# A change to a kernel

A Trainium2 kernel in Tile. Each change is traced through the code before it is run; then its result is given, and at the end why.

## The inputs

From the reference program:

~~~python
D_MODEL = 2048
BATCH = 1
SEQ = 256
DEPTH = 1
N_MIXERS = 4
MEM_LEN = 256
RMS_EPS = 1e-6
NEG = -1e30
BIG = 1e30
SSD_EXPAND = 2
SSD_D_INNER = SSD_EXPAND * D_MODEL
SSD_HEAD_DIM = 64
SSD_N_HEADS = SSD_D_INNER // SSD_HEAD_DIM
SSD_N_GROUPS = 8
SSD_HPG = SSD_N_HEADS // SSD_N_GROUPS
SSD_D_STATE = 128
SSD_CONV = 4
SSD_CHUNK = 128
SSD_CONV_DIM = SSD_D_INNER + 2 * SSD_N_GROUPS * SSD_D_STATE
SSD_IN_DIM = SSD_D_INNER + SSD_CONV_DIM + SSD_N_HEADS
NSA_HEAD_DIM = 128
NSA_N_HEADS = D_MODEL // NSA_HEAD_DIM
NSA_KV_GROUPS = 4
NSA_HPG = NSA_N_HEADS // NSA_KV_GROUPS
NSA_KV_DIM = NSA_KV_GROUPS * NSA_HEAD_DIM
NSA_CMP_BLOCK = 32
NSA_CMP_STRIDE = 16
NSA_CMP_HIDDEN = 256
NSA_SLC_BLOCK = 64
NSA_TOPK = 16
NSA_N_LOCAL = 2
NSA_WINDOW = 512
NSA_Q_BLOCK = 64
NSA_WIN_Q_BLOCK = 128
NSA_IN_DIM = NSA_N_HEADS * NSA_HEAD_DIM + 6 * NSA_KV_DIM + 3 * NSA_N_HEADS
SGU_CHUNK = 128
SGU_WIDTH = 2 * D_MODEL
SGU_GROUPS = 8
SGU_GROUP_DIM = SGU_WIDTH // SGU_GROUPS
XA_HEADS = 4
~~~

The reference program's inputs, by name, type and shape:

~~~text
x: float32 [1, 256, 2048]
mem: float32 [1, 256, 2048]
norm_pre: float32 [1, 3, 2048]
norm_post: float32 [1, 3, 2048]
norm_mem: float32 [1, 2048]
ssd_w_in: float32 [1, 2048, 10304]
ssd_conv_w: float32 [1, 4, 6144]
ssd_conv_b: float32 [1, 6144]
ssd_dt_bias: float32 [1, 64]
ssd_a_log: float32 [1, 64]
ssd_d: float32 [1, 64]
ssd_norm_g: float32 [1, 4096]
ssd_w_out: float32 [1, 4096, 2048]
nsa_w_in: float32 [0, 2048, 5168]
nsa_cmp_pos: float32 [0, 2, 32, 128]
nsa_cmp_w1: float32 [0, 2, 4096, 256]
nsa_cmp_w2: float32 [0, 2, 256, 128]
nsa_w_out: float32 [0, 2048, 2048]
sgu_w_in: float32 [0, 2048, 8192]
sgu_b_in: float32 [0, 8192]
sgu_ln_g: float32 [0, 4096]
sgu_w_spatial: float32 [0, 8, 128, 128]
sgu_b_spatial: float32 [0, 8, 128]
sgu_w_out: float32 [0, 4096, 2048]
pool_w_in: float32 [0, 2048, 2048]
pool_w_group: float32 [0, 4, 512, 512]
pool_scale: float32 [0, 4, 512]
pool_w_out: float32 [0, 2048, 2048]
xa_w_q: float32 [1, 2048, 512]
xa_w_kv: float32 [1, 2048, 1024]
xa_w_o: float32 [1, 512, 2048]
ffn_w_up: float32 [1, 2048, 11264]
ffn_conv_w: float32 [1, 3, 11264]
ffn_conv_b: float32 [1, 11264]
ffn_w_down: float32 [1, 5632, 2048]
~~~

## The kernel

This version passes the check below.

~~~python
from contextlib import ExitStack
import concourse.bass as bass
import concourse.tile as tile
from concourse import mybir
from concourse._compat import with_exitstack
F32 = mybir.dt.float32
FR = mybir.dt.float32r
I32 = mybir.dt.int32
AF = mybir.ActivationFunctionType
OP = mybir.AluOpType
T = 256
DM = 2048
KD = DM // 128
DI = 4096
NH = 64
NG = 8
NP = DI // 128
XH = 4
FH = 5632
NF = FH // 128
EPS = 1e-6
SETS = ((0, 15), (15, 30), (30, 44))
GS = 16
PV = {}
_o = 0
for _n, _w in (("pre", 3 * KD), ("post", 3 * KD), ("gmem", KD), ("cw", 48 * 4), ("cb", 48), ("ng", NP),
               ("dsk", NP), ("fw", 2 * NF * 3), ("fb", 2 * NF), ("dtb", 1)):
    PV[_n] = _o
    _o += _w
PVN = _o
RAW_BUFS, SPLIT_BUFS = 3, 5
class Slot:
    def __init__(self):
        self.lanes, self.pe, self.early, self.late, self.tail, self.opener = [], {}, [], [], [], None
@with_exitstack
def hybrid_layer_kernel(ctx, tc, xT, memT, pvd, alog, w_dt, w_in, w_kv, w_q, w_out, w_o, w_up, w_dn, out):
    nc = tc.nc
    V, S, P, PE = nc.vector, nc.scalar, nc.gpsimd, nc.tensor
    consts = ctx.enter_context(tc.tile_pool(name="consts", bufs=1))
    rawp = ctx.enter_context(tc.tile_pool(name="raw", bufs=RAW_BUFS))
    splitp = ctx.enter_context(tc.tile_pool(name="split", bufs=SPLIT_BUFS))
    psum = ctx.enter_context(tc.tile_pool(name="psum", bufs=1, space=bass.MemoryType.PSUM))
    dram = ctx.enter_context(tc.tile_pool(name="dram", bufs=1, space=bass.MemoryType.DRAM))
    ctx.enter_context(tc.manual_schedule())
    pv = consts.tile([128, PVN], F32, name="pv")
    H = consts.tile([128, KD, 2 * T], FR, name="H")
    G = consts.tile([128, GS, 2 * T], FR, name="G")
    m = consts.tile([128, KD, T], F32, name="m")
    jp = consts.tile([128, 128], I32, name="jp")
    ident = consts.tile([128, 128], F32, name="ident")
    tri = consts.tile([128, 128], F32, name="tri")
    after = consts.tile([128, 128], F32, name="after")
    fold = consts.tile([128, 64], F32, name="fold")
    ones = consts.tile([128, 1], F32, name="ones")
    mhalf = consts.tile([128, 2], F32, name="mhalf")
    ry = consts.tile([128, 2], F32, name="ry")
    def col(name, j):
        return pv[:, PV[name] + j:PV[name] + j + 1]
    chunks, hi_t, lo_t, raw_t = [], {}, {}, {}
    state = {"dma": 0, "hi": 0, "lo": 0, "limit": 0}
    def issue_dma(c):
        src, n = chunks[c][:2]
        raw_t[c] = rawp.tile([128, 2048], F32, name="raw")
        nc.sync.dma_start(raw_t[c][:, :n], src)
    def dma_upto(c):
        while state["dma"] < min(c, len(chunks)):
            issue_dma(state["dma"])
            state["dma"] += 1
    def span(c, h):
        return h * 1024, min(chunks[c][1], (h + 1) * 1024)
    def split_hi(c, h):
        kind = chunks[c][2]
        if kind == "dt":
            if h == 0:
                hi = splitp.tile([128, 1024], FR, name="hi")
                lo = splitp.tile([128, 1024], FR, name="lo")
                hi_t[c, 0], lo_t[c, 0] = hi, lo
                r = raw_t[c][:, :1024].rearrange("p (k n) -> p k n", n=64)
                for t, q in ((hi, 0), (lo, 8)):
                    S.activation(t.rearrange("p (k a n) -> p k a n", a=2, n=64)[:, :, 0], r[:, q:q + 8], AF.Copy)
            return
        a, b = span(c, h)
        hi_t[c, h] = splitp.tile([128, 1024], FR, name="hi")
        S.activation(hi_t[c, h][:, :b - a], raw_t[c][:, a:b], AF.Copy)
    def split_lo(c, h):
        kind = chunks[c][2]
        if kind == "dt":
            if h == 0:
                r = raw_t[c][:, :1024].rearrange("p (k n) -> p k n", n=64)
                for t, q in ((hi_t[c, 0], 0), (lo_t[c, 0], 8)):
                    t4 = t.rearrange("p (k a n) -> p k a n", a=2, n=64)
                    V.tensor_tensor(t4[:, :, 1], r[:, q:q + 8], t4[:, :, 0].bitcast(F32), op=OP.subtract)
            return
        a, b = span(c, h)
        lo_t[c, h] = splitp.tile([128, 1024], FR, name="lo")
        V.tensor_tensor(lo_t[c, h][:, :b - a], raw_t[c][:, a:b], hi_t[c, h][:, :b - a].bitcast(F32),
                        op=OP.subtract)
    def hi_upto(e):
        while state["hi"] < min(e, 2 * len(chunks)):
            c, h = divmod(state["hi"], 2)
            dma_upto(c + 1)
            split_hi(c, h)
            state["hi"] += 1
    def split_upto(e):
        while state["lo"] < min(e, 2 * len(chunks)):
            c, h = divmod(state["lo"], 2)
            hi_upto(state["lo"] + 1)
            split_lo(c, h)
            state["lo"] += 1
            if h == 1:
                dma_upto(c + 1 + RAW_BUFS)
    def fill():
        if state["lo"] < state["hi"]:
            split_upto(state["lo"] + 1)
        hi_upto(min(state["hi"] + 1, state["limit"]))
        step()
    bg = []
    def step(n=1):
        while bg and n:
            if next(bg[0], bg) is bg:
                bg.pop(0)
            else:
                n -= 1
    def run(fn, *args):
        g = fn(*args)
        if hasattr(g, "__next__"):
            for _ in g:
                fill()
    def w_part(c, k, which):
        h, k = divmod(k, 8)
        return (hi_t if which == 0 else lo_t)[c, h][:, k * 128:(k + 1) * 128]
    slots = []
    def new_chunk(src, n, kind="w"):
        chunks.append((src, n, kind))
        return len(chunks) - 1
    def slot():
        slots.append(Slot())
        return len(slots) - 1
    hooked = {}
    def sl(i):
        return hooked.setdefault(i, Slot())
    def add_block(src, n, mov, post, lane_of=None):
        s = slot() if lane_of is None else lane_of
        c = new_chunk(src, n)
        slots[s].lanes.append((c, 0, mov, post, None))
        return s
    def mm3(ps, whi, wlo, xhi, xlo, start, stop):
        PE.matmul(ps, whi, xhi, start=start, stop=False)
        PE.matmul(ps, whi, xlo, start=False, stop=False)
        PE.matmul(ps, wlo, xhi, start=False, stop=stop)
    def hilo(dst, src, scale=None):
        hi, lo = dst
        if scale is None:
            S.activation(hi, src, AF.Copy)
            yield
            V.tensor_tensor(lo, src, hi.bitcast(F32), op=OP.subtract)
        else:
            S.activation(hi, src, AF.Copy, scale=scale)
            yield
            V.scalar_tensor_tensor(lo, src, scale, hi.bitcast(F32), op0=OP.mult, op1=OP.subtract)
    def now(g):
        for _ in g:
            pass
    def halves(t):
        return t[:, 0:T], t[:, T:2 * T]
    class Norm:
        def __init__(self, pool, dim, prior=None, keep=None, name="rb"):
            self.pool, self.dim, self.prior, self.keep, self.name, self.n = pool, dim, prior, keep, name, 0
        def add(self, sq, eng=None, last=False):
            if self.n == 0:
                self.accs = [sq]
            elif last:
                self.accs.append(sq)
            else:
                (eng or V).tensor_tensor(self.accs[0], self.accs[0], sq, op=OP.add)
            self.n += 1
        def split(self):
            self.accs = [self.accs[0][:, 0], self.accs[0][:, 1]]
        def pe_add(self, sq, last):
            if self.n == 0:
                self.pss = [psum.tile([128, 512], F32, name="ms", bufs=2) for _ in range(2)]
            for t in range(2):
                PE.matmul(self.pss[t][:, 0:1], sq[:, t * 128:(t + 1) * 128], ones, start=(self.n == 0), stop=last)
            self.n += 1
        def pe1(self):
            ps = psum.tile([128, 512], F32, name="ms", bufs=2)
            self.pss = [ps, ps[:, 1:]]
            for t in range(2):
                for i, a in enumerate(self.accs):
                    PE.matmul(ps[:, t:t + 1], a[:, t * 128:(t + 1) * 128], ones, start=(i == 0),
                              stop=(i == len(self.accs) - 1))
            self.root()
        def root(self):
            v = self.pool.tile([128, 2], F32, name="nv", bufs=2)
            r = self.keep if self.keep is not None else self.pool.tile([128, 2], F32, name="nr", bufs=2)
            for t in range(2):
                V.tensor_scalar(v[:, t:t + 1], self.pss[t][:, 0:1], 1.0 / self.dim, EPS if self.prior is None else None,
                                op0=OP.mult, **({"op1": OP.add} if self.prior is None else {}))
            if self.prior is not None:
                q = self.prior
                V.tensor_tensor(v, v, q, op=OP.mult)
                V.tensor_tensor(v, v, q, op=OP.mult)
                V.tensor_scalar(v, v, EPS, None, op0=OP.add)
            P.tensor_tensor(r, v, mhalf, op=OP.pow)
            if self.prior is not None:
                P.tensor_tensor(r, r, self.prior, op=OP.mult)
            self.r = r
        def pe2(self, copy=True):
            ps = psum.tile([128, 512], F32, name="ms", bufs=2)
            for t in range(2):
                PE.transpose(ps[:, t * 128:(t + 1) * 128], self.r[:, t:t + 1].to_broadcast([128, 128]), ident)
            self.wide = ps[:, :T]
            if copy:
                self.rbc = self.pool.tile([128, T], F32, name=self.name, bufs=1 if self.name != "rb" else 2)
                V.tensor_copy(self.rbc, ps[:, :T])
    nc.scalar.dma_start(pv, pvd)
    P.iota(jp, pattern=[[1, 128]], base=0, channel_multiplier=-1)
    V.memset(ones, 1.0)
    V.memset(mhalf, -0.5)
    def make_consts():
        V.tensor_scalar(ident, jp, 0.0, None, op0=OP.is_equal)
        V.tensor_scalar(tri, jp, 0.0, None, op0=OP.is_ge)
        V.tensor_scalar(after, jp, 0.0, None, op0=OP.is_lt)
        V.tensor_tensor(fold, ident[:, 0:64], ident[:, 64:128], op=OP.add)
    phA = ExitStack()
    wA = phA.enter_context(tc.tile_pool(name="wA", bufs=1))
    B = {}
    movG = [G[:, k] for k in range(GS)]
    movH = [H[:, k] for k in range(KD)]
    x_norm = Norm(wA, DM, name="rx")
    def load_t(dst, src, j):
        nc.sync.dma_start(dst[:, 4 * j:4 * j + 4], src[:, 4 * j:4 * j + 4])
    def pair(k, t=None):
        return (m if t is None else t)[:, 2 * k:2 * k + 2]
    def x_sq(j):
        sq = wA.tile([128, 2, T], F32, name="rows", bufs=3)
        S.activation(sq, pair(j), AF.Square)
        for k in range(2 * j, 2 * j + 2):
            V.tensor_scalar(m[:, k], m[:, k], col("pre", k), None, op0=OP.mult)
        for k in range(2):
            x_norm.pe_add(sq[:, k], j == KD // 2 - 1 and k == 1)
    def x_h(j):
        def fn():
            V.tensor_tensor(pair(j), pair(j), wide(x_norm.rbc), op=OP.mult)
            now(hilo((pair(j, H)[:, :, 0:T], pair(j, H)[:, :, T:]), pair(j)))
        return fn
    def wide(rbc):
        return rbc[:, None, :].to_broadcast([128, 2, T])
    dtt = wA.tile([128, 2, NH], F32, name="dtt", bufs=1)
    acs = wA.tile([128, 2, NH], F32, name="acs", bufs=1)
    nrem = wA.tile([128, NH], F32, name="rem", bufs=1)
    nega = wA.tile([128, NH], F32, name="nega", bufs=1)
    rows_d = dram.tile([NH, T], F32, name="rows_d")
    def dt_mm(c):
        def fn(ps, k):
            w = (hi_t if k < 8 else lo_t)[c, 0][:, (k % 8) * 128:(k % 8 + 1) * 128]
            PE.matmul(ps[:, :T], w, H[:, k, 0:T], start=(k == 0), stop=False)
            PE.matmul(ps[:, :T], w, H[:, k, T:], start=False, stop=(k == KD - 1))
        return fn
    def dt_post(ps):
        t = wA.tile([128, T], F32, name="u", bufs=3)
        S.activation(t, ps[:, :T], AF.Identity, bias=col("dtb", 0))
        B["dtT"] = t
    def dt2():
        ps = psum.tile([128, 512], F32, name="ms", bufs=2)
        for t in range(2):
            PE.matmul(ps[:, t * NH:(t + 1) * NH], B["dtT"][:, t * 128:(t + 1) * 128], fold, start=True, stop=True)
        n = 2 * NH
        w = wA.tile([128, 768], F32, name="D", bufs=2)
        x, a, e, z, z2, p = (w[:, i * n:(i + 1) * n] for i in range(6))
        S.activation(x, ps[:, :n], AF.Copy)
        S.activation(nega, nega, AF.Exp)
        yield
        V.scalar_tensor_tensor(a, x, -1.0, x, op0=OP.mult, op1=OP.min)
        S.activation(e, a, AF.Exp)
        yield
        V.tensor_scalar(a, e, 2.0, None, op0=OP.add)
        V.reciprocal(p, a)
        yield
        V.tensor_tensor(z, e, p, op=OP.mult)
        V.tensor_tensor(z2, z, z, op=OP.mult)
        yield
        V.tensor_scalar(p, z2, 2.0 / 15, None, op0=OP.mult)
        for i in (13, 11, 9, 7, 5, 3):
            V.scalar_tensor_tensor(p, p, 2.0 / i, z2, op0=OP.add, op1=OP.mult)
        V.scalar_tensor_tensor(p, p, 2.0, z, op0=OP.add, op1=OP.mult)
        yield
        dt = dtt.rearrange("p a b -> p (a b)")
        V.scalar_tensor_tensor(dt, x, 0.0, p, op0=OP.max, op1=OP.add)
        B["a"] = a
        for t in range(2):
            V.scalar_tensor_tensor(a[:, t * NH:(t + 1) * NH], dtt[:, t], -1.0, nega, op0=OP.mult, op1=OP.mult)
    def dt3():
        a = B["a"]
        ps = psum.tile([128, 512], F32, name="ms", bufs=2)
        for t in range(2):
            PE.matmul(ps[:, t * NH:(t + 1) * NH], tri, a[:, t * NH:(t + 1) * NH], start=True, stop=True)
        PE.matmul(ps[:, 2 * NH:3 * NH], after, a[:, :NH], start=True, stop=True)
        V.tensor_copy(acs.rearrange("p a b -> p (a b)"), ps[:, :2 * NH])
        S.activation(nrem, ps[:, 2 * NH:3 * NH], AF.Copy, scale=-1.0)
    def dt4():
        ps = psum.tile([128, 512], F32, name="ms", bufs=2)
        for t in range(2):
            PE.transpose(ps[0:64, t * 128:(t + 1) * 128], acs[:, t], ident)
        r = wA.tile([64, T], F32, name="rowt", bufs=1)
        S.activation(r, ps[0:64, :T], AF.Copy)
        nc.sync.dma_start(rows_d, r)
    ssd_norm = Norm(wA, DI, keep=ry)
    def conv(ps, blk, dst):
        u = wA.tile([128, T], F32, name="u", bufs=3)
        w = PV["cw"] + 4 * blk
        S.activation(u, ps[:, :T], AF.Identity, bias=col("cb", blk), scale=pv[:, w + 3:w + 4])
        yield
        for j in (2, 1, 0):
            d = 3 - j
            V.scalar_tensor_tensor(u[:, d:], ps[:, :T - d], pv[:, w + j:w + j + 1], u[:, d:],
                                   op0=OP.mult, op1=OP.add)
        S.activation(dst, u, AF.Silu)
    def bc_post(which, blk):
        def post(ps):
            t = wA.tile([128, T], F32, name="xsT", bufs=2)
            yield from conv(ps, blk, t)
            yield
            d = wA.tile([128, 2 * T], FR, name=which, bufs=1)
            yield from hilo(halves(d), t)
            B[which] = d
        return post
    def cb_mm(g):
        def fn():
            ps = psum.tile([128, 512], F32, name="ms", bufs=2)
            b, c = B["BT"], B["CT"]
            for st, (o, l0) in enumerate(((0, 0), (256, 128))):
                bh, bl = b[:, st * 128:(st + 1) * 128], b[:, T + st * 128:T + (st + 1) * 128]
                mm3(ps[:, o:o + T - l0], bh, bl, c[:, l0:T], c[:, T + l0:], True, True)
            cb = wA.tile([128, 3, 2, 128], F32, name="cbm", bufs=2)
            p3 = ps[:, :384].rearrange("p (a b) -> p a b", b=128)
            for h in range(2):
                V.tensor_tensor(cb[:, 0:3:2, h], p3[:, 0:3:2], tri[:, None, :].to_broadcast([128, 2, 128]), op=OP.mult)
                S.activation(cb[:, 1, h], p3[:, 1], AF.Copy)
            B["cb", g] = cb
        return fn
    def load_rows(i):
        def fn():
            r = wA.tile([128, 2, T], F32, name="rows", bufs=3)
            src = rows_d[2 * i:2 * i + 2]
            nc.sync.dma_start(r, bass.AP(tensor=src.tensor, offset=src.offset, ap=[[0, 128], [T, 2], [1, T]]))
            B["rows", i] = r
        return fn
    def decay(i):
        def fn():
            r = B.pop(("rows", i))
            d = wA.tile([128, 768], F32, name="D", bufs=2)
            d4 = d.rearrange("p (a h l) -> p a h l", a=3, h=2)
            for h in range(2):
                j = 2 * i + h
                S.activation(d4[:, 0, h], r[:, h, 0:128], AF.Relu, bias=acs[:, 0, j:j + 1], scale=-1.0)
                S.activation(d4[:, 1, h], r[:, h, 128:], AF.Relu, bias=nrem[:, j:j + 1], scale=-1.0)
                S.activation(d4[:, 2, h], r[:, h, 128:], AF.Relu, bias=acs[:, 1, j:j + 1], scale=-1.0)
            S.activation(d, d, AF.Exp, scale=-1.0)
            B["D", i] = d
        return fn
    def mk_m(i):
        def fn():
            d = B.pop(("D", i))
            cb = B["cb", i // 4].rearrange("p a h l -> p (a h l)")
            V.tensor_tensor(d, d, cb, op=OP.mult)
            mh = wA.tile([128, 768], FR, name="Mh", bufs=1)
            ml = wA.tile([128, 768], FR, name="Ml", bufs=1)
            yield from hilo((mh, ml), d)
            B["M", i] = (mh, ml)
        return fn
    def xs_post(i):
        def post(ps):
            t = wA.tile([128, T], F32, name="xsT", bufs=2)
            yield from conv(ps, i, t)
            B["xsT", i] = t
        return post
    def xs_tr(i):
        def fn():
            t = B["xsT", i]
            ps = psum.tile([128, 512], F32, name="pt", bufs=1)
            for j in range(2):
                PE.transpose(ps[:, j * 128:(j + 1) * 128], t[:, j * 128:(j + 1) * 128], ident)
            B["pt", i] = ps
        return fn
    def xdt(i):
        def fn():
            ps = B.pop(("pt", i))
            f = wA.tile([128, T], F32, name="xd", bufs=1)
            V.tensor_tensor(f.rearrange("p (a h c) -> p a h c", a=2, h=2),
                            ps[:, :T].rearrange("p (a h c) -> p a h c", a=2, h=2),
                            dtt[:, :, 2 * i:2 * i + 2, None].to_broadcast([128, 2, 2, 64]), op=OP.mult)
            d = wA.tile([128, 2 * T], FR, name="xdr", bufs=1)
            yield from hilo(halves(d), f)
            B["xd", i] = d
        return fn
    def y_mm(i):
        def fn():
            mh, ml = B.pop(("M", i))
            d = B.pop(("xd", i))
            ps = psum.tile([128, 512], F32, name="py", bufs=1)
            mm3(ps[:, :], d[:, 0:128], d[:, 256:384], mh[:, 0:512], ml[:, 0:512], True, False)
            mm3(ps[:, 256:512], d[:, 128:256], d[:, 384:512], mh[:, 512:768], ml[:, 512:768], False, True)
            B["y", i] = ps
        return fn
    def z_post(i):
        def post(ps):
            t = wA.tile([128, T], F32, name="sz", bufs=2)
            S.activation(t, ps[:, :T], AF.Silu)
            B["sz", i] = t
        return post
    def y_post(i):
        def fn():
            y = B.pop(("y", i)).rearrange("p (a h l) -> p a h l", a=2, h=2)
            x = B.pop(("xsT", i)).rearrange("p (a l) -> p a l", a=2)
            sz = B.pop(("sz", i))
            t = wA.tile([128, T], F32, name="yt", bufs=1)
            t3 = t.rearrange("p (a l) -> p a l", a=2)
            for h in range(2):
                q = slice(64 * h, 64 * h + 64)
                V.scalar_tensor_tensor(t3[q], x[q], pv[q, PV["dsk"] + i:PV["dsk"] + i + 1], y[q, :, h],
                                       op0=OP.mult, op1=OP.add)
            V.tensor_tensor(t, t, sz, op=OP.mult)
            yield from hilo(halves(G[:, i % GS]), t, col("ng", i))
            sq = wA.tile([128, T], F32, name="sqy", bufs=2)
            S.activation(sq, t, AF.Square)
            yield
            ssd_norm.add(sq)
        return fn
    def hook(s, kind, fn, k=None):
        x = sl(s)
        if kind == "pe":
            x.pe.setdefault(k, []).append(fn)
        else:
            getattr(x, kind).append(fn)
    order = []
    for g in range(NG):
        order += [("C", g), ("B", g)]
        if g == 0:
            order.append(("dt", 0))
        if g == NG // 2:
            order += [("wo", j) for j in range(KD)]
        for i in range(4 * g, 4 * g + 4):
            order += [("x", i), ("z", i)]
    order += [("wo2", j) for j in range(KD)]
    def wout_post(half, j):
        def post(ps):
            if half == 0:
                S.activation(m[:, j], ps[:, :T], AF.Copy)
                return
            V.tensor_tensor(m[:, j], ps[:, :T], m[:, j], op=OP.add)
            for jj in (() if j < 2 else (0, 1, 2) if j == 2 else (j,)):
                sq = B["wB"].tile([128, T], F32, name="sqB" if jj else "accB", bufs=2 if jj else 1)
                S.activation(sq, m[:, jj], AF.Square)
                S.activation(m[:, jj], m[:, jj], AF.Copy, scale=col("post", jj))
                yield
                B["n1"].add(sq, last=jj == KD - 1)
        return post
    pos = {}
    for kind, i in order:
        pos[kind, i] = 0 if kind in ("B", "dt") and i == 0 else slot()
    def lane(s, src, n, mov, post):
        c = new_chunk(src, n)
        slots[s].lanes.append((c, 0, mov, post, None))
    blk_no = 0
    for kind, i in order:
        s = pos[kind, i]
        if kind in ("C", "B"):
            blk = 32 + (8 if kind == "C" else 0) + i
            lane(s, w_in[blk_no], 2048, movH, bc_post(kind + "T", blk))
            blk_no += 1
            if kind == "B":
                hook(s + 2, "pe", cb_mm(i), 2)
        elif kind == "dt":
            c_dt = new_chunk(w_dt, 1024, "dt")
            slots[s].lanes.append((c_dt, 0, movH, dt_post, dt_mm(c_dt)))
            hook(s + 1, "pe", dt2, 8)
            hook(s + 2, "pe", dt3, 4)
            hook(s + 2, "pe", dt4, 11)
        elif kind == "x":
            lane(s, w_in[blk_no], 2048, movH, xs_post(i))
            blk_no += 1
            d = 2 if i < 2 else 0
            if i % 2 == 0:
                r = s + 2 if i == 0 else s - 1
                hook(r, "early", load_rows(i))
                hook(r, "early", load_rows(i + 1))
                hook(s + 1 + d, "early", decay(i))
                hook(s + 1 + d, "early", decay(i + 1))
            if i < 2:
                hook(s + 2, "pe", xs_tr(i), 4 if i == 0 else 12)
                hook(s + 2, "late", xdt(i))
                hook(s + 3 if i == 0 else s + 2, "late", mk_m(i))
                hook(s + 4 if i == 0 else s + 3, "pe", y_mm(i), 6 if i == 0 else 10)
                hook(s + 4 if i == 0 else s + 3, "late", y_post(i))
            elif i < NP - 1:
                hook(s + 2, "early", mk_m(i))
                hook(s + 2, "pe", xs_tr(i), 4)
                hook(s + 2, "late", xdt(i))
                hook(s + 3, "pe", y_mm(i), 6)
                hook(s + 3, "late", y_post(i))
            else:
                hook(s + 1, "pe", xs_tr(i), 14)
                hook(s + 1, "late", mk_m(i))
                hook(s + 1, "late", xdt(i))
                hook(s + 2, "pe", y_mm(i), 6)
                hook(s + 2, "pe", y_post(i), 7)
        elif kind == "z":
            lane(s, w_in[blk_no], 2048, movH, z_post(i))
            blk_no += 1
        else:
            half = 0 if kind == "wo" else 1
            lane(s, w_out[half * KD + i], 2048, movG, wout_post(half, i))
    w2_0 = pos["wo2", 0]
    def open_b():
        phA.close()
        wB = B["wB"] = ctx.enter_context(tc.tile_pool(name="wB", bufs=1))
        B["x"] = wB.tile([128, KD, T], F32, name="x", bufs=1)
        B["n1"] = Norm(wB, DM, prior=ry)
        B["nm"] = Norm(wB, DM, name="rmem")
        B["K"] = B["o"] = wB.tile([128, XH, 2 * T], FR, name="KT", bufs=1)
        B["V"] = wB.tile([128, XH, 2, 2, 128], FR, name="Vt", bufs=1)
        for j in range(4):
            load_t(B["x"], memT, j)
        bg.append(mem_job())
    def mem_job():
        wB = B["wB"]
        for j in range(KD // 2):
            x = pair(j, B["x"])
            for k in range(2):
                yield from hilo(halves(H[:, 2 * j + k]), x[:, k], col("gmem", 2 * j + k))
            sq = wB.tile([128, 2, T], F32, name="sq2" if j else "acc2", bufs=2 if j else 1)
            S.activation(sq, x, AF.Square)
            yield
            B["nm"].add(sq)
            if j % 2:
                load_t(B["x"], xT, j // 2)
        B["nm"].split()
    open_slot = w2_0 + 2
    hook(open_slot, "pe", ssd_norm.pe1, 0)
    sl(open_slot).opener = open_b
    hook(w2_0 + KD - 1, "late", lambda: step(10 ** 6))
    def res_pair(j, rbc, gpre, dst):
        wB = B["wB"]
        x = pair(j, B["x"])
        V.tensor_tensor(pair(j), pair(j), wide(rbc), op=OP.mult)
        V.tensor_tensor(x, x, pair(j), op=OP.add)
        his = [hilo(halves(dst[:, 2 * j + k]), x[:, k], col("pre", gpre * KD + 2 * j + k)) for k in range(2)]
        for h in his:
            next(h)
        sq = wB.tile([128, 2, T], F32, name="acc2" if j == 0 else "sq2", bufs=2 if j else 1)
        S.activation(sq, x, AF.Square)
        yield
        for h in his:
            now(h)
        return sq
    def v_post(h):
        def post(ps):
            wB = B["wB"]
            t = wB.tile([128, T], F32, name="ev", bufs=2)
            V.tensor_tensor(t, ps[:, :T], B["nm"].rbc, op=OP.mult)
            B["vT", h] = t
        return post
    def k_post(h):
        def post(ps):
            t = B["wB"].tile([128, T], F32, name="ev", bufs=2)
            V.tensor_tensor(t, ps[:, :T], B["nm"].rbc, op=OP.mult)
            yield from hilo(halves(B["K"][:, h]), t)
        return post
    def v_tr(h):
        def fn():
            t = B.pop(("vT", h))
            ps = psum.tile([128, 512], F32, name="pt", bufs=1)
            for j in range(2):
                PE.transpose(ps[:, j * 128:(j + 1) * 128], t[:, j * 128:(j + 1) * 128], ident)
            p3 = ps[:, :T].rearrange("p (a b) -> p a b", b=128)
            yield from hilo((B["V"][:, h, 0], B["V"][:, h, 1]), p3)
        return fn
    def q_post(h):
        def post(ps):
            wB = B["wB"]
            t = wB.tile([128, T], F32, name="ev", bufs=2)
            V.tensor_tensor(t, ps[:, :T], B["n2"].rbc, op=OP.mult)
            q = wB.tile([128, 2 * T], FR, name="q", bufs=1)
            yield from hilo(halves(q), t)
            B["q", h] = q
        return post
    SC = 128 ** -0.5
    def s_mm(h):
        def fn():
            q = B.pop(("q", h))
            ps = psum.tile([128, 512], F32, name="py", bufs=1)
            for t in range(2):
                mm3(ps[:, t * T:(t + 1) * T], q[:, t * 128:(t + 1) * 128], q[:, T + t * 128:T + (t + 1) * 128],
                    B["K"][:, h, 0:T], B["K"][:, h, T:], True, True)
            B["s", h] = ps
        return fn
    def smax(h):
        def fn():
            wB = B["wB"]
            s3 = B.pop(("s", h)).rearrange("p (t k) -> p t k", t=2)
            mx = wB.tile([128, 2], F32, name="mx", bufs=2)
            sm = wB.tile([128, 2], F32, name="sm", bufs=2)
            yield
            V.tensor_reduce(mx, s3, axis=mybir.AxisListType.X, op=OP.max)
            V.tensor_scalar(mx, mx, -SC, None, op0=OP.mult)
            p = wB.tile([128, 2, T], F32, name="p", bufs=1)
            for t in range(2):
                S.activation(p[:, t], s3[:, t], AF.Exp, bias=mx[:, t:t + 1], scale=SC, accum_out=sm[:, t:t + 1])
            yield
            V.reciprocal(sm, sm)
            for t in range(2):
                V.tensor_scalar(p[:, t], p[:, t], sm[:, t:t + 1], None, op0=OP.mult)
            B["p", h] = p
        return fn
    def p_tr(h):
        def fn():
            p = B.pop(("p", h))
            wB = B["wB"]
            ps = psum.tile([128, 512], F32, name="ms", bufs=2)
            for mt in range(2):
                for t in range(2):
                    PE.transpose(ps[:, mt * T + t * 128:mt * T + (t + 1) * 128], p[:, t, mt * 128:(mt + 1) * 128],
                                 ident)
            pt = wB.tile([128, 2, 2 * T], FR, name="pT", bufs=1)
            yield from hilo((pt[:, 0], pt[:, 1]), ps)
            B["pT", h] = pt
        return fn
    def o_mm(h):
        def fn():
            pt = B.pop(("pT", h))
            v = B["V"]
            ps = psum.tile([128, 512], F32, name="pt", bufs=1)
            for mt in range(2):
                mm3(ps[:, :T], v[:, h, 0, mt], v[:, h, 1, mt], pt[:, 0, mt * T:(mt + 1) * T],
                    pt[:, 1, mt * T:(mt + 1) * T], mt == 0, mt == 1)
            B["op", h] = ps
        return fn
    def o_post(h):
        def fn():
            yield from hilo(halves(B["o"][:, h]), B.pop(("op", h))[:, :T])
        return fn
    at = {}
    for kind, h in (("k", 0), ("k", 1), ("k", 2), ("k", 3), ("v", 0), ("v", 1), ("q", 0), ("q", 1), ("q", 2), ("v", 2),
                    ("q", 3), ("v", 3)):
        if kind == "k":
            at[kind, h] = add_block(w_kv[h], 2048, movH, k_post(h))
        elif kind == "v":
            at[kind, h] = add_block(w_kv[XH + h], 2048, movH, v_post(h))
        else:
            at[kind, h] = add_block(w_q[h], 2048, movG, q_post(h))
    s_k0, s_q0, s_wo = at["k", 0], at["q", 0], at["v", 3] + 1
    hook(s_k0, "pe", lambda: B["nm"].pe1(), 2)
    hook(s_k0, "pe", lambda: B["n1"].pe1(), 6)
    hook(s_k0, "pe", lambda: B["nm"].pe2(), 7)
    hook(s_k0, "pe", lambda: B["n1"].pe2(), 12)
    def res1():
        B["n2"] = Norm(B["wB"], DM)
        for j in range(KD // 2):
            sq = yield from res_pair(j, B["n1"].rbc, 1, G)
            B["n2"].add(sq)
        B["n2"].split()
    hook(s_k0, "late", lambda: bg.append(res1()))
    for s in range(s_k0, s_q0 - 1):
        hook(s, "late", lambda: step(4))
    hook(s_q0, "early", lambda: step(10 ** 6))
    hook(s_q0, "pe", lambda: B["n2"].pe1(), 12)
    hook(s_q0, "pe", lambda: B["n2"].pe2(), 16)
    for h in range(XH):
        s = at["q", h]
        hook(s + 1, "pe", s_mm(h), 6)
        hook(s + 1, "late", smax(h))
        if h < XH - 1:
            hook(s + 2, "pe", p_tr(h), 8)
            hook(s + 3, "pe", o_mm(h), 4)
            hook(s + 3, "pe", o_post(h), 5)
        else:
            hook(s + 1, "tail", p_tr(h))
    for h in range(XH):
        hook(at["v", h] + 1, "pe", v_tr(h), 2)
    hook(s_wo, "pe", o_mm(XH - 1), 6)
    hook(s_wo, "pe", o_post(XH - 1), 7)
    def wo_post(j):
        def post(ps):
            wB = B["wB"]
            sq = wB.tile([128, T], F32, name="accB" if j == 0 else "sqB", bufs=2 if j else 1)
            if j == 0:
                B["n3"] = Norm(wB, DM)
            S.activation(sq, ps[:, :T], AF.Square)
            S.activation(m[:, j], ps[:, :T], AF.Copy, scale=col("post", KD + j))
            yield
            B["n3"].add(sq, last=j == KD - 1)
        return post
    class MovO:
        def __getitem__(self, k):
            return B["o"][:, k]
        def __len__(self):
            return XH
    for j in range(KD):
        if j % 4 == 0:
            c = new_chunk(w_o[j // 4], 2048)
        s = s_wo if 0 < j < 4 else slot()
        slots[s].lanes.append((c, 4 * (j % 4), MovO(), wo_post(j), None))
    def fconv(ps, blk, dst_name, silu):
        wB = B["wB"]
        t = wB.tile([128, T], F32, name="ev", bufs=2)
        V.tensor_tensor(t, ps[:, :T], B["n4"].rbc, op=OP.mult)
        u = wB.tile([128, T], F32, name="fu", bufs=2)
        w = PV["fw"] + 3 * blk
        S.activation(u, t, AF.Identity, bias=col("fb", blk), scale=pv[:, w + 2:w + 3])
        yield
        for j in (1, 0):
            d = 2 - j
            V.scalar_tensor_tensor(u[:, d:], t[:, :T - d], pv[:, w + j:w + j + 1], u[:, d:],
                                   op0=OP.mult, op1=OP.add)
        if silu:
            s = wB.tile([128, T], F32, name="sg", bufs=2)
            S.activation(s, u, AF.Silu)
            return s
        return u
    def gate_post(f):
        def post(ps):
            B["gate", f] = yield from fconv(ps, f, "sg", True)
        return post
    def val_post(f):
        def post(ps):
            u = yield from fconv(ps, NF + f, "uv", False)
            V.tensor_tensor(u, u, B.pop(("gate", f)), op=OP.mult)
            yield from hilo(halves(G[:, f % GS]), u)
        return post
    def dn_post(si, j):
        def post(ps):
            wB = B["wB"]
            if si == 0:
                S.activation(m[:, j], ps[:, :T], AF.Copy)
                return
            V.tensor_tensor(m[:, j], ps[:, :T], m[:, j], op=OP.add)
            if si == len(SETS) - 1:
                if j == 0:
                    B["n5"] = Norm(wB, DM)
                sq = wB.tile([128, T], F32, name="accB" if j == 0 else "sqB", bufs=2 if j else 1)
                S.activation(sq, m[:, j], AF.Square)
                S.activation(m[:, j], m[:, j], AF.Copy, scale=col("post", 2 * KD + j))
                yield
                B["n5"].add(sq, last=j == KD - 1)
        return post
    up_no = 0
    first_up = len(slots)
    def add_up(f):
        nonlocal up_no
        if f == 0:
            s = add_block(w_up[up_no], 2048, movH, gate_post(f))
            add_block(w_up[up_no + 1], 2048, movH, val_post(f), lane_of=s)
        else:
            add_block(w_up[up_no], 2048, movH, gate_post(f))
            add_block(w_up[up_no + 1], 2048, movH, val_post(f))
        up_no += 2
    done = 0
    dn_no = 0
    for si, (f0, f1) in enumerate(SETS):
        while done < min(f1 + 1, NF):
            add_up(done)
            done += 1
        for j in range(KD):
            add_block(w_dn[si][j], (f1 - f0) * 128, [G[:, f % GS] for f in range(f0, f1)], dn_post(si, j))
    def chain3():
        B["n3"].pe1()
        B["n3"].pe2()
        B["n4"] = Norm(B["wB"], DM)
    def res2(j):
        def fn():
            B["sq", j] = yield from res_pair(j, B["n3"].rbc, 2, H)
        return fn
    def res2_sum(j):
        def fn():
            sq = B.pop(("sq", j))
            for k in range(2):
                B["n4"].pe_add(sq[:, k], j == KD // 2 - 1 and k == 1)
        return fn
    hook(first_up, "pe", chain3, 0)
    for j in range(KD // 2):
        hook(first_up, "pe", res2(j), 4 * j)
        hook(first_up, "pe", res2_sum(j), 4 * j + 4)
    hook(first_up, "pe", lambda: B["n4"].root(), 2 * KD)
    hook(first_up, "pe", lambda: B["n4"].pe2(), 2 * KD)
    for c in (0, 1):
        raw_t[c] = rawp.tile([128, 2048], F32, name="raw")
        for h in range(2):
            hi_t[c, h] = splitp.tile([128, 1024], FR, name="hi")
            lo_t[c, h] = splitp.tile([128, 1024], FR, name="lo")
    for j in range(4):
        load_t(m, xT, j)
    for j in range(4):
        for c in (0, 1):
            nc.sync.dma_start(raw_t[c][:, 512 * j:512 * (j + 1)], chunks[c][0][:, 512 * j:512 * (j + 1)])
    nc.scalar.dma_start(nega, bass.AP(tensor=alog.tensor, offset=alog.offset, ap=[[0, 128], [1, NH]]))
    state.update(dma=2, hi=4, lo=4)
    dma_upto(3)
    make_consts()
    for j in range(KD // 2):
        x_sq(j)
    x_norm.root()
    x_norm.pe2()
    def w_first(j):
        for c in (0, 1):
            q = slice(512 * (j % 2), 512 * (j % 2) + 512)
            now(hilo((hi_t[c, j // 2][:, q], lo_t[c, j // 2][:, q]), raw_t[c][:, 512 * j:512 * (j + 1)]))
    w_first(0)
    for j in range(KD // 2):
        hook(0, "pe", x_h(j), 6 * j)
        if j in (1, 3, 5):
            hook(0, "pe", lambda j=j: w_first(j // 2 + 1), 6 * j)
    prev = []
    for i, s in enumerate(slots):
        hk = sl(i)
        need = max(ln[0] for ln in s.lanes) + 1
        state["limit"] = 2 * min(ln[0] for ln in s.lanes) + SPLIT_BUFS
        if hk.opener:
            for ln, ps in prev:
                run(ln[3], ps)
            prev = []
            for fn in hk.pe.pop(0, []):
                run(fn)
            hk.opener()
        split_upto(2 * need)
        for ln, ps in prev:
            if ln[3]:
                run(ln[3], ps)
        for fn in hk.early:
            run(fn)
        lanes = s.lanes
        nk = max([len(ln[2]) for ln in lanes], default=0)
        cnt = 0
        pss = [psum.tile([128, 512], F32, name="pj", bufs=4) for _ in lanes]
        hooks = dict(hk.pe)
        for k in range(nk):
            for ln, ps in zip(lanes, pss):
                for kk in sorted(hooks):
                    if kk <= cnt:
                        for fn in hooks.pop(kk):
                            run(fn)
                c, off, mov = ln[0], ln[1], ln[2]
                cnt += 1
                if ln[4]:
                    ln[4](ps, k)
                    continue
                x = mov[k]
                n = len(mov)
                mm3(ps[:, :T], w_part(c, off + k, 0), w_part(c, off + k, 1), x[:, 0:T], x[:, T:2 * T],
                    k == 0, k == n - 1)
        for kk in sorted(hooks):
            for fn in hooks[kk]:
                run(fn)
        prev = list(zip(lanes, pss))
        for fn in hk.late + hk.tail:
            run(fn)
        hi_upto(state["limit"])
        split_upto(state["limit"] - 1)
    for ln, ps in prev:
        run(ln[3], ps)
    n5, wB = B["n5"], B["wB"]
    n5.pe1()
    n5.pe2(copy=False)
    for j in range(KD // 2):
        V.tensor_tensor(pair(j), pair(j), wide(n5.wide), op=OP.mult)
        V.tensor_tensor(pair(j), pair(j, B["x"]), pair(j), op=OP.add)
        nc.sync.dma_start(pair(j, out), pair(j))
def _layout(inp):
    import numpy as np
    a = {k: np.asarray(v) for k, v in inp.items()}
    def blocks(w, cols):
        k, n = w.shape
        return np.ascontiguousarray(w.reshape(k // 128, 128, n // cols, cols).transpose(2, 1, 0, 3))
    def vec(v):
        return np.asarray(v).reshape(-1, 128).T
    f = {}
    for n, v in (("xT", a["x"]), ("memT", a["mem"])):
        f[n] = np.ascontiguousarray(v[0].T.reshape(KD, 128, T).transpose(1, 0, 2))
    cw = a["ssd_conv_w"][0]
    fw = a["ffn_conv_w"][0]
    dtb = np.zeros((128, 1), np.float32)
    dtb[:NH, 0] = a["ssd_dt_bias"][0]
    f["pvd"] = np.ascontiguousarray(np.concatenate([
        vec(a["norm_pre"][0]), vec(a["norm_post"][0]), vec(a["norm_mem"][0]),
        cw.reshape(4, 48, 128).transpose(2, 1, 0).reshape(128, -1), vec(a["ssd_conv_b"][0]),
        vec(a["ssd_norm_g"][0]), vec(np.repeat(a["ssd_d"][0], 64)),
        fw.reshape(3, 2 * NF, 128).transpose(2, 1, 0).reshape(128, -1), vec(a["ffn_conv_b"][0]), dtb], axis=1))
    f["alog"] = np.ascontiguousarray(a["ssd_a_log"][0].reshape(1, NH))
    wi = a["ssd_w_in"][0]
    f["w_dt"] = blocks(wi[:, DI + 6144:], 64).reshape(128, -1)
    wb = blocks(wi[:, :DI + 6144], 128)
    order = []
    for g in range(NG):
        order += [64 + 8 + g, 64 + g]
        for i in range(4 * g, 4 * g + 4):
            order += [32 + i, i]
    f["w_in"] = wb[order].reshape(80, 128, 2048)
    f["w_kv"] = blocks(a["xa_w_kv"][0], 128).reshape(8, 128, 2048)
    f["w_q"] = blocks(a["xa_w_q"][0], 128).reshape(4, 128, 2048)
    wo = blocks(a["ssd_w_out"][0], 128).reshape(KD, 128, 2, KD, 128)
    f["w_out"] = np.ascontiguousarray(wo.transpose(2, 0, 1, 3, 4)).reshape(2 * KD, 128, 2048)
    w = blocks(a["xa_w_o"][0], 128).reshape(4, 4, 128, 4, 128)
    f["w_o"] = np.ascontiguousarray(w.transpose(0, 2, 1, 3, 4)).reshape(4, 128, 2048)
    wu = blocks(a["ffn_w_up"][0], 128).reshape(2, NF, 128, 2048)
    f["w_up"] = np.ascontiguousarray(wu.transpose(1, 0, 2, 3)).reshape(2 * NF, 128, 2048)
    wd = blocks(a["ffn_w_down"][0], 128)
    for i, (f0, f1) in enumerate(SETS):
        f[f"w_dn{i}"] = np.ascontiguousarray(wd[:, :, f0:f1]).reshape(KD, 128, (f1 - f0) * 128)
    return f
_INS = ["xT", "memT", "pvd", "alog", "w_dt", "w_in", "w_kv", "w_q", "w_out", "w_o", "w_up", "w_dn0", "w_dn1", "w_dn2"]
def kernel(**inputs):
    import numpy as _np
    import concourse.bacc as _bacc
    import concourse.tile as _tile
    from concourse import mybir as _mybir
    from concourse.bass_utils import run_bass_kernel_spmd as _run
    nc = _bacc.Bacc("TRN2", target_bir_lowering=False, num_devices=1)
    f = _layout(inputs)
    arrays, args = {}, {}
    for name in _INS:
        a = f[name]
        arrays[f"in_{name}_dram"] = a
        args[name] = nc.dram_tensor(f"in_{name}_dram", a.shape, _mybir.dt.from_np(a.dtype), kind="ExternalInput").ap()
    o = nc.dram_tensor("out_dram", (128, KD, T), _mybir.dt.float32, kind="ExternalOutput").ap()
    dn = [args.pop(f"w_dn{i}") for i in range(len(SETS))]
    with _tile.TileContext(nc) as tc:
        hybrid_layer_kernel(tc, *[args[n] for n in _INS if n in args], dn, o)
    r = _run(nc, [arrays], core_ids=[0])
    got = r.results[0]["out_dram"]
    return _np.ascontiguousarray(got.transpose(2, 1, 0)).reshape(1, T, DM)
~~~

## The check

Each version is built for the chip and then run in the instruction-level simulator with its race detector on. The run must end, and the outputs must be finite and agree with the reference within bounds. A version can fail by a data race, a semaphore race, a deadlock, NaN or inf, wrong values, a read of memory that it has not written, or a refusal by the build. The simulator fills memory that was never written with NaN and refuses most reads of bytes that still belong to an earlier tile. Tile gives a tile its slot at its first write; tiles of one tag take their slots in the order in which the code first writes them, while other ready work may be reordered; a deadlock over slots is found when the kernel is built.

## Change 1, to the kernel above

~~~diff
--- before.py
+++ after.py
@@ -41,7 +41,6 @@
     splitp = ctx.enter_context(tc.tile_pool(name="split", bufs=SPLIT_BUFS))
     psum = ctx.enter_context(tc.tile_pool(name="psum", bufs=1, space=bass.MemoryType.PSUM))
     dram = ctx.enter_context(tc.tile_pool(name="dram", bufs=1, space=bass.MemoryType.DRAM))
-    ctx.enter_context(tc.manual_schedule())
     pv = consts.tile([128, PVN], F32, name="pv")
     H = consts.tile([128, KD, 2 * T], FR, name="H")
     G = consts.tile([128, GS, 2 * T], FR, name="G")
@@ -233,7 +232,7 @@
     def pair(k, t=None):
         return (m if t is None else t)[:, 2 * k:2 * k + 2]
     def x_sq(j):
-        sq = wA.tile([128, 2, T], F32, name="rows", bufs=3)
+        sq = wA.tile([128, 2, T], F32, name="rows", bufs=4)
         S.activation(sq, pair(j), AF.Square)
         for k in range(2 * j, 2 * j + 2):
             V.tensor_scalar(m[:, k], m[:, k], col("pre", k), None, op0=OP.mult)
@@ -266,7 +265,7 @@
         for t in range(2):
             PE.matmul(ps[:, t * NH:(t + 1) * NH], B["dtT"][:, t * 128:(t + 1) * 128], fold, start=True, stop=True)
         n = 2 * NH
-        w = wA.tile([128, 768], F32, name="D", bufs=2)
+        w = wA.tile([128, 768], F32, name="dtw", bufs=1)
         x, a, e, z, z2, p = (w[:, i * n:(i + 1) * n] for i in range(6))
         S.activation(x, ps[:, :n], AF.Copy)
         S.activation(nega, nega, AF.Exp)
@@ -341,27 +340,28 @@
         return fn
     def load_rows(i):
         def fn():
-            r = wA.tile([128, 2, T], F32, name="rows", bufs=3)
+            r = wA.tile([128, 2, T], F32, name="rows", bufs=4)
             src = rows_d[2 * i:2 * i + 2]
             nc.sync.dma_start(r, bass.AP(tensor=src.tensor, offset=src.offset, ap=[[0, 128], [T, 2], [1, T]]))
             B["rows", i] = r
         return fn
+    dec = wA.tile([128, 4, 768], F32, name="dec", bufs=1)
     def decay(i):
         def fn():
             r = B.pop(("rows", i))
-            d = wA.tile([128, 768], F32, name="D", bufs=2)
-            d4 = d.rearrange("p (a h l) -> p a h l", a=3, h=2)
+            d4 = dec[:, i % 4].rearrange("p (a h l) -> p a h l", a=3, h=2)
             for h in range(2):
                 j = 2 * i + h
                 S.activation(d4[:, 0, h], r[:, h, 0:128], AF.Relu, bias=acs[:, 0, j:j + 1], scale=-1.0)
                 S.activation(d4[:, 1, h], r[:, h, 128:], AF.Relu, bias=nrem[:, j:j + 1], scale=-1.0)
                 S.activation(d4[:, 2, h], r[:, h, 128:], AF.Relu, bias=acs[:, 1, j:j + 1], scale=-1.0)
-            S.activation(d, d, AF.Exp, scale=-1.0)
-            B["D", i] = d
-        return fn
+                yield
+        return fn
+    def decay_exp():
+        S.activation(dec, dec, AF.Exp, scale=-1.0)
     def mk_m(i):
         def fn():
-            d = B.pop(("D", i))
+            d = dec[:, i % 4]
             cb = B["cb", i // 4].rearrange("p a h l -> p (a h l)")
             V.tensor_tensor(d, d, cb, op=OP.mult)
             mh = wA.tile([128, 768], FR, name="Mh", bufs=1)
@@ -481,12 +481,16 @@
             lane(s, w_in[blk_no], 2048, movH, xs_post(i))
             blk_no += 1
             d = 2 if i < 2 else 0
-            if i % 2 == 0:
-                r = s + 2 if i == 0 else s - 1
-                hook(r, "early", load_rows(i))
-                hook(r, "early", load_rows(i + 1))
-                hook(s + 1 + d, "early", decay(i))
-                hook(s + 1 + d, "early", decay(i + 1))
+            if i == 0:
+                for q in range(4):
+                    hook(s + 2, "early", load_rows(q))
+                    hook(s + 3, "early", decay(q))
+                hook(s + 3, "early", decay_exp)
+            elif i % 4 == 0:
+                for q in range(4):
+                    hook(max(3, s - 9 + 2 * q), "early", load_rows(i + q))
+                    hook(s - 7 + 2 * q, "late", decay(i + q))
+                hook(s - 1, "late", decay_exp)
             if i < 2:
                 hook(s + 2, "pe", xs_tr(i), 4 if i == 0 else 12)
                 hook(s + 2, "late", xdt(i))
~~~

### Trace

1. The hunks, in diff order.
 - `tc.manual_schedule()` is removed. It touches the issue order of every engine.
 - Tag `rows` goes from 3 to 4 buffers in `x_sq`.
 - The `dt2` work tile moves from tag `D` (2 buffers) to `dtw` (1 buffer, 3072 B).
 - `load_rows` also uses 4 buffers of `rows`.
 - A persistent tile `dec` [128,4,768] appears. `decay(i)` fills `dec[:, i % 4]` and yields after each head. `decay_exp` runs Exp over all of `dec`. `mk_m` reads `dec[:, i % 4]` instead of `B["D", i]`.
 - Hooks now come per group of four: loads and decays spread over slots, then one `decay_exp`.

2. Slot numbers. `("C",0)` takes slot 0, and B0 and dt share it. Then x0=1, z0=2, x1=3, z1=4, x2=5, x3=7, C1=9, B1=10, x4=11, x5=13, x6=15, x7=17, C2=19, x8=21. The sixteen `wo` slots are 41..56, so x16=57 and x20=67. At the end x28=87 and x31=93.

3. Does the first group hold valid data? `dt3` runs in slot 2 at count 4 and `dt4` in slot 2 at count 11, writing `acs`, `nrem` and `rows_d`. `load_rows(0..3)` run in slot 3 early and `decay(0..3)` in slot 4 early, with `decay_exp` registered after them. `mk_m(0)` is slot 4 late, `mk_m(1)` slot 5 late, `mk_m(2)` slot 7 early, `mk_m(3)` slot 9 early. All four quarters of `dec` are written before the first Exp, so no unwritten byte is read.

4. Does the second group overwrite quarters still in use? For i=4, `hook(s - 7 + 2 * q, "late", decay(i + q))` gives slots 4, 6, 8, 10. Slot 4 late holds `mk_m(0)`, registered in the x0 trip, then `decay(4)`. `run` drains the `mk_m` generator, including `hilo`, before the next hook starts. Quarter 1: `mk_m(1)` in 5, `decay(5)` in 6. Quarter 2: 7 against 8. Quarter 3: 9 against 10. Every old reader precedes the new writer in trace order, and Tile orders those accesses through its history of the tile.

5. Could `decay_exp` exponentiate a quarter twice, or miss one? For i=4 it is hooked at s-1 = 10 late, after `decay(7)` in the same list. All four quarters then hold Relu results, and the last old consumer was slot 9. First use is `mk_m(4)` at 13 early. Exactly one Exp per fill.

6. A middle trip, i=8: decays at 14, 16, 18, 20; old `mk_m(4..7)` at 13, 15, 17, 19; Exp at 20; `mk_m(8)` at 23. Across `wo`, i=16: decays 50..56, `mk_m(12..15)` at 33..39, Exp 56, `mk_m(16)` at 59. Then i=20: decays 60, 62, 64, 66 against `mk_m(16..19)` at 59, 61, 63, 65. The last, i=28: decays 80..86, `mk_m(24..27)` at 79..85, Exp 86, `mk_m(28)` at 89 and `mk_m(31)` at 94 late. The indices hold throughout.

7. Loads against buffers. For i=4, `max(3, s - 9 + 2 * q)` gives 3, 4, 6, 8. Slot 3 early therefore issues five loads, rows 0..4, into four buffers. Can load 4 wait for ever? It needs `decay(0)`, traced later, in slot 4 early. `decay(0)` needs rows 0, `acs`, `nrem` and `dec`; none needs load 4, and it takes no new tile.

8. Could the sync queue close a cycle behind load 4, even if kept in trace order? Slot 1 uses chunk 3, slot 3 chunk 5, slot 4 chunk 6. `split_upto(12)` before slot 3's hooks ends chunk 5 and calls `dma_upto(9)`, so the DMAs of chunks 6, 7 and 8 precede load 4. Before `decay(0)`, ACT needs splits up to the slot 4 limit 2*6+5 = 17, half 16, which is chunk 8. The chunk 9 DMA behind load 4 is not needed by then. No cycle, only a delay. `load_rows(5)` in slot 4 early is registered after the decays. Later loads run from slot a early to a+2 late, at most two alive.

9. Space, since the margin is small. Constants: pv 769 columns padded to 3104, H and G 65536, m 16384, four 512 B squares 2048, fold 256, three small ones 96, together 87424. Raw 24576 and split 40960 bring 152960. wA: norms 128, rx 1024, rows 8192, dtt/acs/rem/nega 1536, u 3072, dtw 3072, dec 12288, rowt 1024, xsT 2048, BT/CT 4096, cbm 6144, Mh/Ml 6144, xd/xdr 3072, sz 2048, yt 1024, sqy 2048, together 56960. The total is 209920 B. The Trainium skill's SBUF page gives about 208 KiB usable, so about 2,900 B remain with wA open. The later pool wB sums to 59648 B, more than wA, and replaces it after `phA.close()`.

10. Operands. `d4` is a [128,3,2,128] view of a 768-wide quarter, and its slices are [128,128]. `decay_exp` covers 3072 fp32 elements in SBUF in place, below ScalarE's 64K free-dim limit. `decay_exp` returns None, which `run` accepts; `decay`'s yields only call `fill`, bounded by `limit`, and `bg` is empty in this phase. `dtw` is written by Copy into `x` before use, and e, z, z2, p are written before they are read.

11. Removing manual order: what relied on it? Data dependencies and slot releases are recorded from the trace, and apart from load 4 of step 7 the hunks add no constraint that points forward. The sensitive places are accumulation groups sharing a bank: `pe1` with two `accs` in columns 0 and 1, `cb_mm`, `s_mm`. The skill's PSUM page says a second `first_mm` clears the first group's bits, so swapping t=0,i=1 with t=1,i=0 would lose a sum. Tile keeps two TensorE instructions on one bank in queue order, and none is a row tile, so the groups stay in sequence. `y_mm` overlaps its own columns and is ordered by that overlap.

12. DRAM: `rows_d` is written by one DMA and read by others. Same-queue DMAs are not ordered for a read after a write, so the semaphore must come from tracking the tile. The hand-built pattern keeps `src.tensor`, and the first read still follows slot 2's write in the trace, so the recorded edge covers all 32 reads. The scheduler cannot move a read past that edge.

13. Weighing: no fault is certain. The riskiest new access is `decay(4)` writing `dec[:, 0]` in slot 4 late; the drained `mk_m(0)` ahead of it in the list closes it. The five loads into four buffers only delay one DMA. What remains is free scheduling of the whole kernel, whose inner choices are not printed. A pass is forecast.

Verdict before the run: it passes the check (chance of passing: 80 in 100).

### Result

The version passed the check.

## Why change 1 passed

A near version produced NaN or inf:

~~~text
NonfiniteError: rows_d_92 has 65536 nan elements, 100%
~~~

From that version to this one:

~~~diff
--- before.py
+++ after.py
@@ -489,6 +489,6 @@
             elif i % 4 == 0:
                 for q in range(4):
-                    hook(s - 9 + 2 * q, "early", load_rows(i + q))
-                    hook(s - 8 + 2 * q, "late", decay(i + q))
+                    hook(max(3, s - 9 + 2 * q), "early", load_rows(i + q))
+                    hook(s - 7 + 2 * q, "late", decay(i + q))
                 hook(s - 1, "late", decay_exp)
             if i < 2:
~~~

The place most easily broken is the first load of the second group. For i = 4, s = 11, so `s - 9 + 2 * q` gives 2 at q = 0. Slot 2 runs its "early" hooks before its "pe" hooks, and `dt4`, the only writer of `rows_d`, is a "pe" hook of slot 2 at count 11. The near version therefore traced `load_rows(4)` ahead of the write, so no read-after-write edge could hold it back. Its message names `rows_d_92`, all NaN. The count 65536 equals 128 × 2 × 256, the elements of one broadcast load.

`max(3, s - 9 + 2 * q)` moves that load to slot 3, after the write. The deciding rule, that a read depends only on writes traced before it, comes from the code order and Tile's access tracking; the simulator's NaN fill shows the breach.

The second changed line matters too. `s - 8 + 2 * q` put `decay(4)` in slot 3 late, before `decay(0)` in slot 4 early rewrote `dec[:, 0]`. The second group would have lost that quarter: likely wrong values, not run alone. `s - 7 + 2 * q` gives slot 4 late, behind `mk_m(0)`, and `decay_exp` in slot 10 late follows `decay(7)`.

On a chip. No chip run of this version is shown, and a pass in the simulator leaves that open.

The trace in hindsight. The forecast was right. Steps 3, 4 and 12 decide it: `rows_d` is written in slot 2, first read in slot 3, and each quarter of `dec` is consumed before its refill. Step 7 gives the slots 3, 4, 6, 8 but treats the clamp only as a buffer question; step 12 supplies the ordering reason, without naming the clamp.

Recounted: x16 = 57, x28 = 87, decays 80 to 86, chunk 8 as half 16, 209920 B in all with wA, 59648 B for wB.

The result settles the doubts of steps 7 and 8 about five loads into four buffers, and of step 11 about the removed manual order, for the build and simulator. Steps 11 and 12 rested on Tile's unprinted tracking.

To carry over. When prefetch hooks are moved to slots computed from an offset, evaluate the offset for the first group and compare it, including the early/pe/late order within a slot, with the slot that first writes the source. Do the same for a shared tile indexed modulo the group size: the last reader must come before the refill.
